# A change to a kernel

A Trainium2 kernel in raw Bass for eight cores. Each change is traced through the code before it is run; then its result is given, and at the end why.

## The inputs

From the reference program:

~~~python
D_MODEL = 1024
BATCH = 1
SEQ = 512
DEPTH = 1
N_META = 16
EPS = 1e-6
NEG_INF = -1e30
FOX_HEADS = 8
FOX_HEAD_DIM = 64
FOX_BLOCK = 128
FOX_W = FOX_HEADS * FOX_HEAD_DIM
GDN_HEADS = 8
GDN_HEAD_DIM = 128
GDN_CHUNK = 64
GDN_CONV = 4
GDN_W = GDN_HEADS * GDN_HEAD_DIM
N_BRANCH = 2
D_FF = 2816
FFN_CONV = 3
IN_SIZES = [FOX_W, FOX_W, FOX_W, FOX_HEADS,
            GDN_W, GDN_W, GDN_W, GDN_HEADS, GDN_HEADS,
            GDN_W,
            N_BRANCH * D_MODEL]
D_IN = int(sum(IN_SIZES))
IN_SPLIT = [int(c) for c in np.cumsum(IN_SIZES)[:-1]]
kernel_name = "hybrid_fox_gdn_convffn_trunk"
_drawn_inputs = setup_inputs
def setup_inputs(seed: int = 0) -> dict:
    key = jax.random.key(seed)
    ks = jax.random.split(key, 20)
    f32 = jnp.float32
    def nrm(k, shape, scale):
        return jax.random.normal(k, shape, f32) * scale
    dt = jnp.exp(jax.random.uniform(ks[7], (DEPTH, GDN_HEADS), f32, np.log(1e-3), np.log(1e-1)))
    return {
        "x": nrm(ks[0], (BATCH, SEQ, D_MODEL), 1.0),
        "meta_tokens": nrm(ks[1], (N_META, D_MODEL), 1.0),
        "norm1_g": 1.0 + nrm(ks[2], (DEPTH, D_MODEL), 0.02),
        "w_in": nrm(ks[3], (DEPTH, D_MODEL, D_IN), D_MODEL ** -0.5),
        "fox_f_bias": 2.0 + nrm(ks[4], (DEPTH, FOX_HEADS), 0.5),
        "fox_q_norm_g": 1.0 + nrm(ks[5], (DEPTH, FOX_HEAD_DIM), 0.02),
        "fox_k_norm_g": 1.0 + nrm(ks[6], (DEPTH, FOX_HEAD_DIM), 0.02),
        "gdn_conv_w": nrm(ks[8], (DEPTH, GDN_CONV, 3 * GDN_W), GDN_CONV ** -0.5),
        "gdn_a_log": jnp.log(jax.random.uniform(ks[9], (DEPTH, GDN_HEADS), f32, 1.0, 16.0)),
        "gdn_dt_bias": jnp.log(jnp.expm1(dt)),
        "gdn_norm_g": 1.0 + nrm(ks[10], (DEPTH, GDN_HEAD_DIM), 0.02),
        "w_branch_a": nrm(ks[11], (DEPTH, FOX_W, D_MODEL), FOX_W ** -0.5),
        "w_branch_b": nrm(ks[12], (DEPTH, GDN_W, D_MODEL), GDN_W ** -0.5),
        "w_out": nrm(ks[13], (DEPTH, D_MODEL, D_MODEL), D_MODEL ** -0.5),
        "norm2_g": 1.0 + nrm(ks[14], (DEPTH, D_MODEL), 0.02),
        "w_up": nrm(ks[15], (DEPTH, D_MODEL, 2 * D_FF), D_MODEL ** -0.5),
        "ffn_conv_w": nrm(ks[16], (DEPTH, FFN_CONV, 2 * D_FF), FFN_CONV ** -0.5),
        "w_down": nrm(ks[17], (DEPTH, D_FF, D_MODEL), D_FF ** -0.5),
    }
def setup_inputs(seed=0):
    import zlib
    import numpy as np
    out = dict(_drawn_inputs(seed))
    spreads = {}
    factors = {'norm1_g': 4.06,
     'fox_q_norm_g': 8.0,
     'fox_k_norm_g': 8.0,
     'gdn_norm_g': 7.487,
     'norm2_g': 12.74}
    for name, (base, spread) in spreads.items():
        noise = np.random.default_rng([zlib.crc32(name.encode()), seed]).standard_normal(out[name].shape)
        drawn = base * np.exp(spread * noise) if base else spread * noise
        out[name] = __import__('jax').numpy.asarray(drawn.astype(out[name].dtype))
    for name, factor in factors.items():
        out[name] = (out[name] * factor).astype(out[name].dtype)
    return out
~~~

## The kernel

This version passes the check below. Parts that the changes do not touch are left out, as marked.

~~~python
from contextlib import ExitStack
import numpy as np
import concourse.bass as bass
import concourse.mybir as mybir
F32 = mybir.dt.float32
F32R = mybir.dt.float32r
ACT = mybir.ActivationFunctionType
ALU = mybir.AluOpType
AX = mybir.AxisListType
P = 128
CORES = 8
D = 1024
SEQ = 512
N_META = 16
L = SEQ + N_META
HL = L // 2
T = 88
NT = L // T
KD = D // P
EPS = 1e-6
FOX_HEADS, FOX_DIM = 8, 64
FOX_BLOCKS = FOX_HEADS * FOX_DIM // P
HEADS, DH = 8, 128
HH = HEADS // 2
# ... lines 25 to 27 left out
OUT_TOKENS = SEQ // CORES
OWN = OUT_TOKENS + FFN_TAPS - 1
# ... lines 30 to 37 left out
UNIT = KD * P
TP = 96
ITEM = HH * T
R_F, R_B, R_G, R_END = 0, 32, 64, 96
R_GRP = 32
R_BE, S_END = 96, 128
SELECTS = HEADS
TB = 32
# ... lines 46 to 51 left out
KV = ([("k", j) for j in range(HEADS)] + [("fk", b) for b in range(FOX_BLOCKS)]
# ... lines 53 to 59 left out
POST = ([("a", n) for n in range(A_UNITS)] + [("b", j) for j in range(KD)] + [("out", j) for j in range(KD)]
        + [("up", n) for n in range(2 * FF_BLOCKS)] + [("down", n) for n in range(FF_BLOCKS)])
RING = 6
# ... lines 63 to 148 left out
def unit_loads():
    loads = [(n % RING, [u]) for n, u in enumerate(UNITS[:-len(POST)])]
    sizes = [1] * RING + [V_UNITS, M_UNITS] + [LATE_UNITS] * len(LATE_PLACES)
    left, place = list(POST), 0
    while left:
        loads.append((place, left[:sizes[place]]))
        left = left[sizes[place]:]
        place = (place + 1) % len(sizes)
    return loads
LOADS = unit_loads()
PLACE = {u: (place, i) for place, units in LOADS for i, u in enumerate(units)}
LAST_THERE = [([[]] + [units for p, units in LOADS[:n] if p == place])[-1] for n, (place, _) in enumerate(LOADS)]
NTH_LOAD = {u: sum(p == place for p, _ in LOADS[:n + 1]) for n, (place, units) in enumerate(LOADS) for u in units}
MLP = [u for u in POST if u[0] in ("up", "down")]
UP_UNITS = sum(u[0] == "up" for u in MLP)
GROUP = 4 * P
GROUP_UNITS = KD * GROUP // UNIT
# ... lines 166 to 173 stand in the diff
    for name, w in widths:
# ... lines 175 to 181 stand in the diff
                              ("fq_gain", 1), ("fk_gain", 1),
                              ("gdn_taps", GDN_TAPS * 2 * HEADS), ("q_taps", GDN_TAPS * HEADS),
                              ("ffn_taps", FFN_TAPS * 2 * FF_BLOCKS)])
def build_trunk(nc, x_t, w_small, w_units, params, consts, selects, mask, tri, tri_solved, out_t):
    ctx = ExitStack()
    with ctx:
        def sb(scope, name, shape, dt=F32):
            return scope.enter_context(nc.sbuf_tensor(name, shape, dt))
        sems = {}
        def sem(name):
            if name not in sems:
                sems[name] = ctx.enter_context(nc.semaphore(name))
            return sems[name]
        cst = sb(ctx, "cst", [P, C_COLS])
        prm = sb(ctx, "prm", [P, P_COLS])
        ones = sb(ctx, "ones", [P, P])
# ... lines 198 to 201 left out
        own_sq_flat = sb(ctx, "own_sq", [P, HEADS * OWN + OWN_PAD])
# ... lines 203 to 207 left out
        with ExitStack() as mixing:
            tok = sb(mixing, "tok", [T, NT, S_END])
            a_coef = sb(mixing, "a_coef", [R_END, 2])
            g_end = sb(mixing, "g_end", [P, HEADS, NT])
            fq = sb(mixing, "fq", [P, FOX_BLOCKS, OWN])
            q_in = sb(mixing, "q_in", [P, HEADS, Q_IN])
            q = sb(mixing, "q", [P, HEADS, OWN])
            q_g = sb(mixing, "q_g", [P, HEADS, OWN])
# ... lines 216 to 224 stand in the diff
                x_in = sb(early, "x_in", [P, KD, L])
                sq = sb(early, "sq", [P, 2, L])
                root1 = sb(early, "root1", [P, L])
                h32 = sb(early, "h32", [P, 2, L])
# ... lines 229 to 235 left out
            with ExitStack() as window:
                h_hi = sb(window, "h_hi", [P, KD, L], F32R)
                h_lo = sb(window, "h_lo", [P, KD, L], F32R)
                w_hi = sb(window, "w_hi", [P, 2, UNIT], F32R)
                w_lo = sb(window, "w_lo", [P, 2, UNIT], F32R)
                conv_in = sb(window, "conv_in", [P, 2, GDN_TAPS - 1 + L])
                work = sb(window, "work", [P, 2, L])
# ... lines 243 to 265 left out
        ob_flat = sb(ctx, "ob", [P, HEADS * OWN + OWN_PAD])
        mixed_flat = sb(ctx, "mixed", [P, KD * OWN + OWN_PAD])
        x_res = sb(ctx, "x_res", [P, KD, OWN])
        h2 = sb(ctx, "h2", [P, KD, OWN])
        r_norm2 = sb(ctx, "r_norm2", [OWN, 1])
        ff_conv = sb(ctx, "ff_conv", [P, 2, 2 * GROUP_BLOCKS, OUT_TOKENS])
        ff_tap = sb(ctx, "ff_tap", [P, 2 * GROUP_BLOCKS, OUT_TOKENS])
# ... lines 273 to 278 stand in the diff
        y_low = sb(ctx, "y_low", [OUT_TOKENS, 2, D // 2])
        ff_u = sb(ctx, "ff_u", [P, FF_BLOCKS, OUT_TOKENS])
        ff_u_parts = sb(ctx, "ff_u_parts", [P, FF_BLOCKS, 2, OUT_TOKENS], F32R)
        mlp_lo = sb(ctx, "mlp_lo", [P, MLP_SLOTS, UNIT], F32R)
        ps = ctx.enter_context(nc.psum_tensor("ps", [P, 8, 512], F32))
        v_tok = v_mem[0:TP, :].rearrange("p (t c) -> p t c", t=NT)
        st = [m_mem[0:R_END, i * L:(i + 1) * L] for i in range(4)]
# ... lines 286 to 288 left out
        UNIT_PLACES = [ring[:, i, :] for i in range(RING)] + [v_mem[:, :], m_mem[:, :]]
# ... lines 290 to 292 left out
        own_sq, fox_o = blocks_of(own_sq_flat, HEADS), blocks_of(fox_o_flat, FOX_BLOCKS)
        fq_root = own_sq[:, FOX_BLOCKS:2 * FOX_BLOCKS, :]
        ob, mixed = (blocks_of(b, KD) for b in (ob_flat, mixed_flat))
        def const(name, rows=P, cols=P):
            return cst[0:rows, CONST[name]:CONST[name] + cols]
        def param(name, i=0, rows=P):
            return prm[0:rows, PARAM[name] + i:PARAM[name] + i + 1]
        def pair(a, rows=P):
            return ps[0:rows, 2 * a:2 * a + 2, 0:HL]
        SIDE = 3
# ... lines 303 to 308 left out
        def own_pair(a, rows=P):
            return ps[0:rows, 2 * a:2 * a + 2, 0:BANK_BLOCKS * OWN]
        def own_halves(ap):
            return ap.rearrange("p (h j) t -> p h (j t)", h=2)
        def flat(ap):
# ... lines 314 to 320 stand in the diff
            return UNIT_PLACES[place][:, at:at + P]
        def wait_loaded(engine, unit):
            engine.wait_ge(sem(f"w_loaded{PLACE[unit][0]}"), 16 * NTH_LOAD[unit])
        SIDE_READY, SIDE_FREE = sem("side_ready"), sem("side_free")
        TAKEN = [sem("taken0"), sem("taken1")]
        UNIT_USED = sem("unit_used")
        def group_blocks(g):
# ... lines 328 to 334 stand in the diff
        def input_low(engine, ops, k):
            engine.wait_ge(sem("n1_hi"), k + 1)
            ops.tensor_tensor(h_lo[:, k, :], h32[:, k % 2, :], h_hi[:, k, :].bitcast(F32), ALU.subtract
                              ).then_inc(sem(f"n1_lo{k % 2}"), 1)
        def taps_over_tokens(i):
            at = PARAM["q_taps"] + i * HEADS
            return prm[:, at:at + HEADS].unsqueeze(2).broadcast_to([P, HEADS, OWN])
# ... lines 342 to 350 left out
        def solve(engine, ops, half, j):
            b, cols = lanes[half], TB - 1 - j
            product, rest = outer(half, j, j, cols), b[:, 0:j, j + 1:]
            if j == 1:
                engine.wait_ge(sem(f"lanes_loaded{half}"), 32)
                ops.memset(b.rearrange("p s t -> p (s t)")[:, ::TB + 1], -1.0).then_inc(sem(f"lane_diag{half}"), 1)
                engine.wait_ge(sem(f"lane_diag{half}"), 1)
            else:
                engine.wait_ge(sem(f"solved{half}"), j - 1)
# ... lines 360 to 362 left out
            engine.wait_ge(sem(f"outer{half}"), j)
            ops.tensor_tensor(rest, rest, product, ALU.subtract).then_inc(sem(f"solved{half}"), 1)
# ... lines 365 to 373 left out
        def inv_t_of(half, c, rows=T):
            return inv_t_wide[0:rows, half, c, 0:HH * T].rearrange("p (j t) -> p j t", j=HH)
        n_scan = (T - 1).bit_length()
        st_sum, to_end = st[1 + n_scan % 2], st[2 - n_scan % 2]
# ... lines 378 to 387 stand in the diff
                at = slice(i * KD // X_PARTS, (i + 1) * KD // X_PARTS)
                sp.dma_start(x_in[:, at, :], x_t[:, at, :]).then_inc(sem(f"x_loaded{i}"), 16)
            sp.dma_start(small_raw[:], w_small).then_inc(sem("small_loaded"), 16)
            def from_lanes(half):
# ... lines 392 to 394 left out
                sp.wait_ge(sem("kv_done"), len(KV))
# ... lines 396 to 400 left out
            for n, (place, units) in enumerate(LOADS):
# ... lines 402 to 405 left out
                for last in LAST_THERE[n]:
                    if last in MLP:
                        wait_low(sp, MLP.index(last))
                    elif last[0] == "kv":
                        sp.wait_ge(sem("w_lo"), last[1] + 1)
                    else:
                        sp.wait_ge(UNIT_USED, USED_NO[last])
# ... lines 413 to 419 left out
                sp.dma_start(there, w_units[at:at + len(units)].rearrange("u p w -> p u w")
                             ).then_inc(sem(f"w_loaded{place}"), 16)
                at += len(units)
            for part in range(2):
                sp.wait_ge(sem(f"y_ready{part}"), 1)
                sp.dma_start(out_t[:, part * D // 2:(part + 1) * D // 2], y_out[:, part, :]).then_inc(sem("stored"), 16)
            sp.wait_ge(sem("stored"), 32)
        @block.gpsimd
        def _(pool):
            pool.dma_start(prm[:], params).then_inc(sem("params_loaded"), 16)
# ... lines 430 to 437 stand in the diff
                pool.wait_ge(sem("w_hi"), u + 1)
                slot = PLACE[("kv", u)][0]
                nc.gpsimd.tensor_tensor(w_lo[:, u % 2, :], ring[:, slot, :], w_hi[:, u % 2, :].bitcast(F32),
                                        ALU.subtract).then_inc(sem("w_lo"), 1)
# ... lines 442 to 444 left out
                if u == len(KV) - 4:
                    pool.wait_ge(SIDE_FREE, SIDE_NO[("mats", HEADS - 1)] + 1)
                    pool.wait_ge(sem("decay_own"), HEADS)
                    nc.gpsimd.memset(work[:], 0.0).then_inc(sem("lanes_zeroed1"), 1)
                if u >= len(KV) - 3:
# ... lines 450 to 453 left out
                    if u < len(KV) - 1:
                        pool.wait_ge(sem("solved1"), POOL_SOLVES * (u - len(KV) + 4))
# ... lines 456 to 471 left out
        def _(pe):
# ... lines 473 to 481 left out
            def window_sums(stationary, buf, out, first=True, last=True):
                for half in range(2):
                    mm = nc.tensor.matmul(out[:, half, :], stationary, buf[:, half * HL:(half + 1) * HL],
                                          start=first, stop=last)
                return mm
# ... lines 487 to 490 left out
            def first(_):
                pe.wait_ge(sem("ones"), 1)
# ... lines 493 to 504 left out
                mm.then_inc(sem("kv_done"), 1)
            def kv(u, part):
# ... lines 507 to 512 left out
                if part == 3:
                    mm.then_inc(sem("kv_done"), 1)
# ... lines 515 to 528 left out
            def k_sum(i):
                pe.wait_ge(sem("k_sq"), i + 1)
                if i == 0:
# ... lines 532 to 538 stand in the diff
                pe.wait_ge(sem("stat_rows"), 4)
                for t in range(NT):
                    mm = nc.tensor.transpose(ps[0:T, 6 + t // 3, (t % 3) * S_END:(t % 3 + 1) * S_END],
                                             stat[:, t * T:(t + 1) * T], const("ident"))
                mm.then_inc(SIDE_READY, 1)
            def q_norm(_):
                side_use(("q_norm", 0))
                pe.wait_ge(sem("q_sq"), 1)
                for half in range(2):
                    mm = nc.tensor.matmul(own_pair(SIDE)[:, half, :], ones[:], own_halves(own_sq)[:, half, :],
                                          start=True, stop=True)
                mm.then_inc(SIDE_READY, 1)
            def fq_norm(_):
                side_use(("fq_norm", 0))
                pe.wait_ge(sem("q_sq"), 2)
# ... lines 554 to 559 stand in the diff
                mm.then_inc(SIDE_READY, 1)
            def k_norm(i):
# ... lines 562 to 589 stand in the diff
                    at = slice(t * T, (t + 1) * T)
                    mm = nc.tensor.matmul(ps[0:T, 6 + t // 3, (t % 3) * T:(t % 3 + 1) * T], k_c[:, m, at],
                                          work[:, m % 2, at], start=True, stop=True)
# ... lines 593 to 793 left out
            pe.wait_ge(sem("mixed"), 2)
            for j in range(KD):
                wait_loaded(pe, ("out", j))
# ... lines 797 to 812 stand in the diff
                pe.wait_ge(sem("n2_sq"), 2)
                for k in range(KD):
# ... lines 815 to 840 stand in the diff
                            nc.tensor.matmul(ps[0:OUT_TOKENS, 4 + j // BANK_BLOCKS, j % BANK_BLOCKS * P:
                                                (j % BANK_BLOCKS + 1) * P], x_res[:, j, FFN_TAPS - 1:], const("ident"),
                                             start=False, stop=False)
# ... lines 844 to 851 stand in the diff
                wait_loaded(act, ("kv", u))
                if u >= 2:
                    act.wait_ge(sem("kv_done"), u - 1)
                slot = PLACE[("kv", u)][0]
                nc.scalar.copy(w_hi[:, u % 2, :], ring[:, slot, :]).then_inc(sem("w_hi"), 1)
            def first(_):
# ... lines 858 to 865 left out
                nc.scalar.copy(small_hi[:], small_raw[:]).then_inc(sem("small_hi"), 1)
                for half in range(2):
                    act.wait_ge(sem("n1_sum"), half + 1)
                    nc.scalar.activation(root1[:, half * HL:(half + 1) * HL], pair(0)[:, half, :], ACT.Sqrt,
                                         bias=param("eps"), scale=1.0 / D).then_inc(sem("n1_rooted"), 1)
                for u in range(2):
                    split(u)
                for k in range(KD):
                    act.wait_ge(sem("n1_h"), k + 1)
                    nc.scalar.copy(h_own[:, k, :], h32[:, k % 2, QI0:])
                    nc.scalar.copy(h_hi[:, k, :], h32[:, k % 2, :]).then_inc(sem("n1_hi"), 1)
                act.wait_ge(sem("selects_loaded"), 16)
                nc.scalar.copy(sel_r[:], sel_raw[:]).then_inc(sem("selects"), 1)
            def gates_a(_):
# ... lines 880 to 882 left out
                nc.scalar.activation(st[2][:], st[1][:], ACT.Exp, scale=-1.0).then_inc(sem("stat_steps"), 1)
                nc.scalar.activation(st[3][R_B:R_G, :], st[0][R_B:R_G, :], ACT.Exp).then_inc(sem("beta"), 1)
                nc.scalar.activation(a_coef[:, 0:1], param("a_log", rows=R_END), ACT.Exp).then_inc(sem("coef"), 1)
                act.wait_ge(sem("stat_steps"), 2)
                nc.scalar.activation(st[1][:], st[2][:], ACT.Ln, bias=1.0).then_inc(sem("stat_steps"), 1)
            def split_rows(src, dst, base, name):
                nc.scalar.copy(dst[base:base + R_GRP, :], src).then_inc(sem(name), 1)
# ... lines 890 to 900 left out
                act.wait_ge(sem("kv_done"), u + 1)
# ... lines 902 to 930 left out
            def key_root(step, scale):
                act.wait_ge(SIDE_READY, SIDE_NO[step] + 1)
                nc.scalar.activation(halves(n_root[:]), pair(SIDE, R_GRP), ACT.Sqrt, bias=param("eps", rows=R_GRP),
                                     scale=scale).then_inc(SIDE_FREE, 1)
# ... lines 935 to 965 left out
            def q_norm(_):
                act.wait_ge(SIDE_READY, SIDE_NO[("q_norm", 0)] + 1)
                nc.scalar.activation(own_halves(own_root[:]), own_pair(SIDE), ACT.Sqrt, bias=param("q_bias"),
                                     scale=float(DH)).then_inc(SIDE_FREE, 1)
# ... lines 970 to 973 left out
            def fq_norm(_):
                act.wait_ge(SIDE_READY, SIDE_NO[("fq_norm", 0)] + 1)
                nc.scalar.activation(flat(fq_root), ps[:, 6, 0:FOX_BLOCKS * OWN], ACT.Sqrt,
                                     bias=param("fq_bias")).then_inc(SIDE_FREE, 1)
# ... lines 978 to 1001 left out
                act.wait_ge(sem("kv_done"), len(KV))
# ... lines 1003 to 1005 left out
                nc.scalar.copy(ident_r[:], const("ident", TP, OWN)).then_inc(sem("mask_r"), 1)
# ... lines 1007 to 1035 left out
            nc.scalar.copy(flat(fox_o), ps[:, 5, 0:FOX_BLOCKS * OWN]).then_inc(sem("fox_taken"), 1)
# ... lines 1037 to 1051 left out
            for n, (c, half) in enumerate(CHAINS):
# ... lines 1053 to 1057 left out
                nc.scalar.copy(flat(u_new[0:T, half, :, :]), ps[0:T, 6 + half, :]).then_inc(sem("u_new"), 1)
# ... lines 1059 to 1064 left out
            for half in range(2):
                blocks = slice(half * HH, (half + 1) * HH)
                act.wait_ge(sem("o_raw"), half + 1)
                nc.scalar.activation(own_sq[:, blocks, :], o_raw[:, blocks, :], ACT.Square).then_inc(sem("o_sq"), 1)
            for half in range(2):
                act.wait_ge(sem("o_sum"), half + 1)
                blocks = slice(half * HH, (half + 1) * HH)
                nc.scalar.activation(flat(own_root[:, blocks, :]), own_pair(0)[:, half, :], ACT.Sqrt, bias=param("eps"),
# ... lines 1073 to 1084 stand in the diff
                act.wait_ge(sem("x_gained"), half + 1)
                nc.scalar.copy(h2_hi[:, blocks, :], h2[:, blocks, :]).then_inc(sem("h2_hi"), 1)
                nc.scalar.activation(own_sq[:, blocks, :], x_res[:, blocks, :], ACT.Square).then_inc(sem("n2_sq"), 1)
            for m in range(len(MLP)):
                g, i = divmod(m, GROUP_UNITS)
                if m == 2:
# ... lines 1091 to 1106 stand in the diff
                                   ).then_inc(sem("ff_u_hi"), 1)
                if i == 1 and 0 <= g - 2 < GROUPS:
                    act.wait_ge(sem("ff_conv"), (g - 1) * CONV_STEPS)
                    if g >= 4:
                        act.wait_ge(sem("ff_u"), g - 3)
                    nc.scalar.activation(ff_silu[:, g % 2, :, :], ff_conv[:, g % 2, 0::2, :], ACT.Silu
                                         ).then_inc(sem("ff_silu"), 1)
            act.wait_ge(sem("kv_done"), len(KV) + len(MLP))
            nc.scalar.copy(y_low[:, 0, :], ps[OUT_TOKENS:P, 4, :]).then_inc(sem("y_low0"), 1)
        @block.vector
        def _(dve):
            nc.vector.memset(own_sq_flat[:, HEADS * OWN:], 0.0)
            nc.vector.memset(fox_o_flat[:, FOX_BLOCKS * OWN:], 0.0)
            nc.vector.memset(ones[:], 1.0).then_inc(sem("ones"), 1)
            def first(_):
# ... lines 1122 to 1132 left out
                nc.vector.tensor_tensor(small_lo[:], small_raw[:], small_hi[:].bitcast(F32),
                                        ALU.subtract).then_inc(sem("small_lo"), 1)
                for half in range(2):
                    there = root1[:, half * HL:(half + 1) * HL]
                    dve.wait_ge(sem("n1_rooted"), half + 1)
                    nc.vector.reciprocal(there, there).then_inc(sem("n1_inverted"), 1)
# ... lines 1139 to 1275 left out
            def q_norm(_):
                dve.wait_ge(SIDE_FREE, SIDE_NO[("q_norm", 0)] + 1)
                nc.vector.reciprocal(own_root[:], own_root[:]).then_inc(sem("q_rec"), 1)
                dve.wait_ge(sem("q_rec"), 1)
                nc.vector.tensor_tensor(q[:], q[:], own_root[:], ALU.mult).then_inc(sem("q_normed"), 1)
            def fq_norm(_):
                root = fq_root
                dve.wait_ge(SIDE_FREE, SIDE_NO[("fq_norm", 0)] + 1)
                nc.vector.reciprocal(root, root).then_inc(sem("q_rec"), 1)
# ... lines 1285 to 1291 left out
            def fk_norm(b):
                dve.wait_ge(SIDE_READY, SIDE_NO[("fk_norm", b)] + 1)
                nc.vector.scalar_tensor_tensor(halves(fk[:, b, :]), halves(fk[:, b, :]), param("fk_gain"), pair(SIDE),
                                               ALU.mult, ALU.mult).then_inc(SIDE_FREE, 1)
            def head_g(m):
# ... lines 1297 to 1299 left out
                nc.vector.tensor_tensor(chunks(decay[:]),
                                        chunks(tok[:, :, m:m + 1].broadcast_to([T, NT, T])),
                                        tiles_of(pair(SIDE, T), T), ALU.subtract).then_inc(SIDE_FREE, 1)
# ... lines 1303 to 1306 left out
            def mats(m):
# ... lines 1308 to 1311 left out
                nc.vector.tensor_tensor(chunks(m_t[:, m // HH, :, m % HH, :]), tiles_of(pair(SIDE, T), T), chunks(decay[:]),
                                        ALU.mult).then_inc(SIDE_FREE, 1)
                nc.vector.tensor_tensor(decay_own[:, m, :], decay[:, NT - 1, OWN_IN_CHUNK:],
# ... lines 1315 to 1321 stand in the diff
                dve.wait_ge(SIDE_READY, SIDE_NO[("aqk", 0)] + 1)
                dve.wait_ge(sem("decay_own"), HEADS)
                nc.vector.tensor_tensor(own_halves(a_t[:]), own_pair(SIDE, T), own_halves(decay_own[:]), ALU.mult
                                        ).then_inc(sem("a_t"), 1)
                nc.vector.tensor_tensor(q_g[:], q[:], e_own, ALU.mult).then_inc(sem("q_g"), 1)
                dve.wait_ge(sem("a_t"), 1)
                nc.vector.sem_inc(SIDE_FREE, 1)
            def fox_in(_):
                dve.wait_ge(sem("kv_done"), len(KV))
                nc.vector.memset(mask_r[64:TP, :].bitcast(F32), 0.0).then_inc(sem("zeroed"), 1)
# ... lines 1332 to 1334 left out
                for side in range(2):
                    rows = slice(side * FOX_DIM, (side + 1) * FOX_DIM)
                    nc.vector.tensor_copy(fq_head[rows, side::2, :], fq[rows, :, :]).then_inc(sem("fq_head"), 1)
# ... lines 1338 to 1345 left out
            def take_solved(half):
# ... lines 1347 to 1349 left out
                nc.vector.scalar_tensor_tensor(blocks, blocks, -1.0, mask, ALU.mult, ALU.mult).then_inc(sem("x_t"), 1)
# ... lines 1351 to 1399 left out
            def take_block(n, which):
# ... lines 1401 to 1409 left out
                scale = tok[:, c, row + half * HH:row + (half + 1) * HH].unsqueeze(2).broadcast_to([T, HH, DH])
# ... lines 1411 to 1454 left out
            for half in range(2):
                blocks = slice(half * HH, (half + 1) * HH)
                dve.wait_ge(sem("o_rooted"), half + 1)
                nc.vector.reciprocal(own_root[:, blocks, :], own_root[:, blocks, :]).then_inc(sem("o_normed"), 1)
                dve.wait_ge(sem("o_normed"), 2 * half + 1)
                nc.vector.scalar_tensor_tensor(o_raw[:, blocks, :], o_raw[:, blocks, :], param("gdn_norm"),
                                               own_root[:, blocks, :], ALU.mult, ALU.mult).then_inc(sem("o_normed"), 1)
# ... lines 1462 to 1469 left out
            for half in range(2):
                blocks = slice(half * HH, (half + 1) * HH)
                dve.wait_ge(UNIT_USED, USED_NO[("b", (half + 1) * HH - 1)])
                nc.vector.tensor_tensor(flat(gate[1][:, blocks, :]), flat(gate[1][:, blocks, :]),
                                        ps[:, 2 + half, 0:HH * OWN], ALU.mult).then_inc(sem("gated"), 1)
                dve.wait_ge(sem("gated"), half + 2)
                nc.vector.tensor_tensor(mixed[:, blocks, :], gate[0][:, blocks, :], gate[1][:, blocks, :], ALU.add
                                        ).then_inc(sem("mixed"), 1)
# ... lines 1478 to 1484 stand in the diff
                blocks = slice(half * HH, (half + 1) * HH)
                dve.wait_ge(UNIT_USED, USED_NO[("out", (half + 1) * HH - 1)])
# ... lines 1487 to 1493 left out
                dve.wait_ge(sem("h2_hi"), half + 1)
                nc.vector.tensor_tensor(h2_lo[:, blocks, :], h2[:, blocks, :], h2_hi[:, blocks, :].bitcast(F32),
                                        ALU.subtract).then_inc(sem("h2_lo"), 1)
            def convolve(g):
# ... lines 1498 to 1504 left out
                for i in range(FFN_TAPS):
                    one = taps[:, :, i:i + 1].broadcast_to([P, blocks, OUT_TOKENS])
                    if i:
                        if i >= 2 or g:
                            dve.wait_ge(sem("ff_conv"), g * CONV_STEPS + 2 * i - 1)
                        nc.vector.tensor_tensor(ff_tap[:], src[:, :, i:i + OUT_TOKENS], one, ALU.mult
                                                ).then_inc(sem("ff_conv"), 1)
                        dve.wait_ge(sem("ff_conv"), g * CONV_STEPS + 2 * i)
                        nc.vector.tensor_tensor(total, total, ff_tap[:], ALU.add).then_inc(sem("ff_conv"), 1)
                    else:
                        nc.vector.tensor_tensor(total, src[:, :, 0:OUT_TOKENS], one, ALU.mult
                                                ).then_inc(sem("ff_conv"), 1)
# ... lines 1517 to 1526 stand in the diff
                    nc.vector.tensor_tensor(ff_u[:, group_blocks(g - 2), :], ff_silu[:, g % 2, :, :],
                                            ff_conv[:, g % 2, 1::2, :], ALU.mult).then_inc(sem("ff_u"), 1)
                if i == 2 and 0 <= g - 4 < GROUPS:
                    blocks = group_blocks(g - 4)
                    dve.wait_ge(sem("ff_u_hi"), g - 3)
# ... lines 1532 to 1539 stand in the diff
                dve.wait_ge(sem(f"y_low{part}"), 1)
                nc.vector.tensor_tensor(y_out[:, part, :], ps[0:OUT_TOKENS, 4 + part, :], y_low[:, part, :], ALU.add
                                        ).then_inc(sem(f"y_ready{part}"), 1)
def constants():
    c = np.zeros((P, C_COLS), np.float32)
# ... lines 1545 to 1560 left out
def lay_out(inputs):
# ... lines 1562 to 1570 left out
    def rows(w):
# ... lines 1572 to 1581 left out
        if kind in ("kv", "own"):
# ... lines 1583 to 1606 left out
    for at, sign in ((R_F, -1), (R_B, -1), (R_G, 1)):
# ... lines 1608 to 1635 left out
def kernel(**inputs):
# ... lines 1637 to 1641 left out
    args = [nc.dram_tensor(f"in_{k}", maps[0][f"in_{k}"].shape, mybir.dt.from_np(maps[0][f"in_{k}"].dtype),
                           kind="ExternalInput").ap() for k in names]
# ... lines 1644 to 1650 left out
~~~

## The check

Each version is built for the chip and then run in the instruction-level simulator with its race detector on. The run must end, and the outputs must be finite and agree with the reference within bounds. A version can fail by a data race, a semaphore race, a deadlock, NaN or inf, wrong values, a read of memory that it has not written, or a refusal by the build. The simulator fills memory that was never written with NaN and refuses most reads of bytes that still belong to an earlier tile.

## Change 1, to the kernel above

~~~diff
--- before.py
+++ after.py
@@ -166,8 +166,10 @@
 GROUPS = 2 * D_FF // GROUP
 GROUP_BLOCKS = GROUP // P // 2
 MLP_SLOTS = 6
-ON_POOL = [m for m in range(len(MLP)) if m % GROUP_UNITS == GROUP_UNITS - 1]
-ON_VECTOR = [m for m in range(len(MLP)) if m not in ON_POOL]
+SPLIT_MLP = [m for m, (kind, n) in enumerate(MLP) if kind == "down" or n // GROUP_UNITS % 2 == 0]
+SPLIT_NO = {m: i for i, m in enumerate(SPLIT_MLP)}
+ON_POOL = SPLIT_MLP[GROUP_UNITS - 1::GROUP_UNITS]
+ON_VECTOR = [m for m in SPLIT_MLP if m not in ON_POOL]
 USED_NO = {u: n + 1 for n, u in enumerate([u for u in UNITS if u[0] != "kv" and u not in MLP])}
 def side_by_side(widths):
     at, out = 0, {}
@@ -175,7 +177,7 @@
         out[name] = at
         at += w
     return out, at
-CONST, C_COLS = side_by_side([("ident", P), ("ones64", P), ("row_of", 2 * R_GRP), ("row_of64", 2 * R_GRP),
+CONST, C_COLS = side_by_side([("ident", P), ("ones64", P), ("row_of", R_GRP + P), ("row_of64", R_GRP + P),
                               ("incl", T), ("incl_block", TB)])
 PARAM, P_COLS = side_by_side([("norm1", KD), ("norm2", KD), ("gdn_norm", 1), ("stat_bias", 1), ("stat_sign", 1),
                               ("a_log", 1), ("eps", 1), ("q_bias", 1), ("fq_bias", 1),
@@ -216,9 +218,9 @@
             e_own = q_in[:, :, 0:OWN]
             decay_own = sb(mixing, "decay_own", [T, HEADS, OWN])
             nf_hl = sb(mixing, "nf_hl", [P, L], F32R)
-            g_hl = sb(mixing, "g_hl", [2 * R_GRP, L], F32R)
-            b_hl = sb(mixing, "b_hl", [2 * R_GRP, L], F32R)
-            n_hl = sb(mixing, "n_hl", [2 * R_GRP, L], F32R)
+            g_hl = sb(mixing, "g_hl", [P, L], F32R)
+            b_hl = sb(mixing, "b_hl", [P, L], F32R)
+            n_hl = sb(mixing, "n_hl", [P, L], F32R)
             sel_r = sb(mixing, "sel_r", [P, SELECTS, P], F32R)
             n_root = sb(mixing, "n_root", [R_GRP, L])
             with ExitStack() as early:
@@ -273,6 +275,8 @@
         ff_silu = sb(ctx, "ff_silu", [P, 2, GROUP_BLOCKS, OUT_TOKENS])
         h2_hi = sb(ctx, "h2_hi", [P, KD, OWN], F32R)
         h2_lo = sb(ctx, "h2_lo", [P, KD, OWN], F32R)
+        h2_n = sb(ctx, "h2_n", [P, KD, OWN])
+        r_rows = sb(ctx, "r_rows", [P, OWN])
         mlp_hi = sb(ctx, "mlp_hi", [P, MLP_SLOTS, UNIT], F32R)
         up_tok = sb(ctx, "up_tok", [OWN, 2, GROUP])
         y_out = sb(ctx, "y_out", [OUT_TOKENS, 2, D // 2])
@@ -314,7 +318,7 @@
             return ap.rearrange("p j t -> p (j t)")
         def row_of(n, name="row_of"):
             at = CONST[name] + R_GRP - 1 - n
-            return cst[:, at:at + R_GRP]
+            return cst[:, at:at + P]
         def unit_tile(unit, k):
             place, i = PLACE[unit]
             at = i * UNIT + k * P
@@ -328,7 +332,9 @@
             return slice(g * GROUP_BLOCKS, (g + 1) * GROUP_BLOCKS)
         CONV_STEPS = 2 * FFN_TAPS - 1
         def wait_low(engine, m):
-            if m in ON_POOL:
+            if m not in SPLIT_NO:
+                engine.wait_ge(sem("kv_done"), len(KV) + m + 1)
+            elif m in ON_POOL:
                 engine.wait_ge(sem("w_lo"), len(KV) + ON_POOL.index(m) + 1)
             else:
                 engine.wait_ge(sem("w_lo_mlp"), ON_VECTOR.index(m) + 1)
@@ -378,10 +384,11 @@
         CHAINS = [(c, half) for c in range(NT) for half in range(2)]
         block = ctx.enter_context(nc.Block())
         def split_low(engine, ops, m):
-            engine.wait_ge(sem("w_hi"), len(KV) + m + 1)
+            slot = SPLIT_NO[m] % MLP_SLOTS
+            engine.wait_ge(sem("w_hi"), len(KV) + SPLIT_NO[m] + 1)
             place, i = PLACE[MLP[m]]
-            return ops.tensor_tensor(mlp_lo[:, m % MLP_SLOTS, :], UNIT_PLACES[place][:, i * UNIT:(i + 1) * UNIT],
-                                     mlp_hi[:, m % MLP_SLOTS, :].bitcast(F32), ALU.subtract)
+            return ops.tensor_tensor(mlp_lo[:, slot, :], UNIT_PLACES[place][:, i * UNIT:(i + 1) * UNIT],
+                                     mlp_hi[:, slot, :].bitcast(F32), ALU.subtract)
         @block.sync
         def _(sp):
             for i in range(X_PARTS):
@@ -430,8 +437,11 @@
             pool.wait_ge(sem(f"x_loaded{X_PARTS - 1}"), 16)
             pool.dma_start(cst[:], consts).then_inc(sem("const_loaded"), 16)
             pool.dma_start(sel_raw[:], selects).then_inc(sem("selects_loaded"), 16)
-            nc.gpsimd.memset(v_tok[64:TP, :, :], 0.0).then_inc(sem("v_tok_zeroed"), 1)
-            pool.wait_ge(sem("v_tok_zeroed"), 1)
+            nc.gpsimd.memset(v_tok[64:TP, :, :], 0.0).then_inc(sem("pool_start"), 1)
+            pool.wait_ge(sem("pool_start"), 1)
+            for rows in (n_hl, g_hl, b_hl):
+                nc.gpsimd.memset(rows[2 * R_GRP:P, :].bitcast(F32), 0.0).then_inc(sem("pool_start"), 1)
+            pool.wait_ge(sem("pool_start"), 4)
             def solve_after(j):
                 return min(len(KV) - 3 + (j - 1) // POOL_SOLVES, len(KV) - 1)
             for u in range(len(KV)):
@@ -532,7 +542,7 @@
                     side_use(("k_root", 0))
                     pe.wait_ge(sem("const_loaded"), 16)
                 last = i == HEADS - 1
-                mm = window_sums(row_of(i), work[:, i % 2, :], pair(SIDE, R_GRP), i == 0, last)
+                mm = window_sums(row_of(i), work[:, i % 2, :], pair(SIDE), i == 0, last)
                 mm.then_inc(SIDE_READY if last else sem("k_sum"), 1)
             def tok_turn(_):
                 side_use(("tok", 0))
@@ -554,6 +564,7 @@
                 nc.tensor.matmul(ps[:, 6, 0:FOX_BLOCKS * OWN], const("ones64"), flat(own_sq[:, 0:FOX_BLOCKS, :]),
                                  start=True, stop=True).then_inc(SIDE_READY, 1)
             def spread(select, rows):
+                pe.wait_ge(sem("pool_start"), 4)
                 for half in range(2):
                     mm = nc.tensor.matmul(ps[:, 6 + half, 0:HL], select, rows[:, half * HL:(half + 1) * HL],
                                           start=True, stop=True)
@@ -562,28 +573,28 @@
                 side_use(("k_norm", i))
                 pe.wait_ge(sem("n_split"), 2)
                 pe.wait_ge(sem("selects"), 1)
-                spread(sel_r[0:2 * R_GRP, i, :], n_hl)
+                spread(sel_r[:, i, :], n_hl)
             def fk_sum(first):
                 if first == 0:
                     side_use(("fk_root", 0))
                 for b in range(first, first + 2):
                     pe.wait_ge(sem("fk_sq"), b + 1)
-                    mm = window_sums(row_of(2 * b, "row_of64"), work[:, b % 2, :], pair(SIDE, R_GRP), b == 0,
+                    mm = window_sums(row_of(2 * b, "row_of64"), work[:, b % 2, :], pair(SIDE), b == 0,
                                      b == FOX_BLOCKS - 1)
                     mm.then_inc(SIDE_READY if b == FOX_BLOCKS - 1 else sem("fk_sum"), 1)
             def fk_norm(b):
                 side_use(("fk_norm", b))
                 pe.wait_ge(sem("n_split"), 4)
                 at = 2 * b * P + P - FOX_DIM
-                spread(sel_r[0:2 * R_GRP, :, :].rearrange("p n c -> p (n c)")[:, at:at + P], n_hl)
+                spread(sel_r[:].rearrange("p n c -> p (n c)")[:, at:at + P], n_hl)
             def head_g(m):
                 side_use(("head_g", m))
                 pe.wait_ge(sem("g_split"), 2)
-                spread(sel_r[0:2 * R_GRP, m, :], g_hl)
+                spread(sel_r[:, m, :], g_hl)
             def head_b(m):
                 side_use(("head_b", m))
                 pe.wait_ge(sem("b_split"), 2)
-                spread(sel_r[0:2 * R_GRP, m, :], b_hl)
+                spread(sel_r[:, m, :], b_hl)
             def mats(m):
                 side_use(("mats", m))
                 for t in range(NT):
@@ -797,16 +808,16 @@
                 post_block(("out", j), j // BANK_BLOCKS, j % BANK_BLOCKS, mixed_flat).then_inc(UNIT_USED, 1)
             def mlp_products(out, m, x, at, first, last):
                 hi, lo = x
-                w_hi_at, w_lo_at = (w[:, m % MLP_SLOTS, at:at + GROUP] for w in (mlp_hi, mlp_lo))
+                w_hi_at, w_lo_at = (w[:, SPLIT_NO[m] % MLP_SLOTS, at:at + GROUP] for w in (mlp_hi, mlp_lo))
                 nc.tensor.matmul(out, hi, w_hi_at, start=first, stop=False)
                 nc.tensor.matmul(out, hi, w_lo_at, start=False, stop=False)
                 return nc.tensor.matmul(out, lo, w_hi_at, start=False, stop=last)
             def turn_up(g):
-                pe.wait_ge(sem("up_taken"), g + 1)
+                pe.wait_ge(sem("up_taken"), g // 2 + 1)
                 if g >= 2:
                     pe.wait_ge(sem("ff_conv"), (g - 1) * CONV_STEPS)
                 for j in range(GROUP // P):
-                    mm = nc.tensor.transpose(ps[:, 2 + g % 2, j * OWN:(j + 1) * OWN], up_tok[:, g % 2, j * P:(j + 1) * P],
+                    mm = nc.tensor.transpose(ps[:, 2 + g % 2, j * OWN:(j + 1) * OWN], up_tok[:, g // 2 % 2, j * P:(j + 1) * P],
                                              const("ident", OWN, OWN))
                 mm.then_inc(sem("up_turned"), 1)
             def second_norm():
@@ -815,26 +826,45 @@
                     mm = nc.tensor.matmul(ps[0:OWN, 6, 0:1], own_sq[:, k, :], ones[:, 0:1], start=(k == 0),
                                           stop=(k == KD - 1))
                 mm.then_inc(sem("n2_sum"), 1)
+                for k in range(KD):
+                    mm = nc.tensor.matmul(ps[:, 7, 0:OWN], ones[:], own_sq[:, k, :], start=(k == 0), stop=(k == KD - 1))
+                mm.then_inc(sem("n2_sum"), 1)
+            def up_native(m, g, i):
+                wait_loaded(pe, MLP[m])
+                pe.wait_ge(sem("n2_rooted"), 5)
+                if g >= 2:
+                    pe.wait_ge(sem("ff_conv"), (g - 1) * CONV_STEPS)
+                for kk in range(KD // GROUP_UNITS):
+                    k = i * KD // GROUP_UNITS + kk
+                    for j in range(GROUP // P):
+                        mm = nc.tensor.matmul(ps[:, 2 + g % 2, j * OWN:(j + 1) * OWN],
+                                              unit_tile(MLP[m], kk * GROUP // P + j), h2_n[:, k, :],
+                                              start=(k == 0 and j == 0),
+                                              stop=(k == KD - 1 and j == GROUP // P - 1))
+                return mm
             for m, (kind, n) in enumerate(MLP):
-                wait_low(pe, m)
+                if m in SPLIT_NO:
+                    wait_low(pe, m)
                 if m in (0, GROUP_UNITS // 2):
                     pe.wait_ge(sem("h2_lo"), 1 + m // (GROUP_UNITS // 2))
-                if kind == "up":
+                if m not in SPLIT_NO:
+                    mm = up_native(m, n // GROUP_UNITS, n % GROUP_UNITS)
+                elif kind == "up":
                     g, i = divmod(n, GROUP_UNITS)
-                    if i == 0 and g >= 2:
-                        pe.wait_ge(sem("up_taken"), g - 1)
+                    if i == 0 and g >= 4:
+                        pe.wait_ge(sem("up_taken"), g // 2 - 1)
                     for kk in range(KD // GROUP_UNITS):
                         k = i * KD // GROUP_UNITS + kk
-                        mm = mlp_products(ps[0:OWN, g % 2, :], m, (h2_hi[:, k, :], h2_lo[:, k, :]), kk * GROUP,
+                        mm = mlp_products(ps[0:OWN, g // 2 % 2, :], m, (h2_hi[:, k, :], h2_lo[:, k, :]), kk * GROUP,
                                           k == 0, k == KD - 1)
                 else:
                     pe.wait_ge(sem("ff_u_lo"), n // GROUP_BLOCKS + 1)
                     both = ff_u_parts[:, n, :, :].rearrange("p s t -> p (s t)")
                     for part in range(2):
                         cols = slice(part * GROUP, (part + 1) * GROUP)
-                        nc.tensor.matmul(ps[:, 4 + part, :], both, mlp_hi[:, m % MLP_SLOTS, cols],
+                        nc.tensor.matmul(ps[:, 4 + part, :], both, mlp_hi[:, SPLIT_NO[m] % MLP_SLOTS, cols],
                                          start=(n == 0), stop=False)
-                        mm = nc.tensor.matmul(ps[:, 4 + part, :], both, mlp_lo[:, m % MLP_SLOTS, cols],
+                        mm = nc.tensor.matmul(ps[:, 4 + part, :], both, mlp_lo[:, SPLIT_NO[m] % MLP_SLOTS, cols],
                                               start=False, stop=(n == FF_BLOCKS - 1))
                     if n == 0:
                         for j in range(KD):
@@ -844,8 +874,9 @@
                 mm.then_inc(sem("kv_done"), 1)
                 if m == 1:
                     second_norm()
-                if m % GROUP_UNITS == 0 and 1 <= m // GROUP_UNITS <= GROUPS:
-                    turn_up(m // GROUP_UNITS - 1)
+                g, i = divmod(m, GROUP_UNITS)
+                if i == 0 and g % 2 and g <= GROUPS:
+                    turn_up(g - 1)
         @block.scalar
         def _(act):
             def split(u):
@@ -1073,12 +1104,13 @@
                                      scale=1.0 / DH).then_inc(sem("o_rooted"), 1)
             def split_high(m):
                 wait_loaded(act, MLP[m])
-                if m >= MLP_SLOTS:
-                    act.wait_ge(sem("kv_done"), len(KV) + m - MLP_SLOTS + 1)
+                s = SPLIT_NO[m]
+                if s >= MLP_SLOTS:
+                    act.wait_ge(sem("kv_done"), len(KV) + SPLIT_MLP[s - MLP_SLOTS] + 1)
                 place, i = PLACE[MLP[m]]
-                nc.scalar.copy(mlp_hi[:, m % MLP_SLOTS, :], UNIT_PLACES[place][:, i * UNIT:(i + 1) * UNIT]
+                nc.scalar.copy(mlp_hi[:, s % MLP_SLOTS, :], UNIT_PLACES[place][:, i * UNIT:(i + 1) * UNIT]
                                ).then_inc(sem("w_hi"), 1)
-            for m in range(MLP_SLOTS):
+            for m in SPLIT_MLP[0:MLP_SLOTS]:
                 split_high(m)
             for half in range(2):
                 blocks = slice(half * HH, (half + 1) * HH)
@@ -1091,16 +1123,19 @@
                     act.wait_ge(sem("n2_sum"), 1)
                     nc.scalar.activation(r_norm2[:], ps[0:OWN, 6, 0:1], ACT.Sqrt, bias=param("eps", rows=OWN),
                                          scale=1.0 / D).then_inc(sem("n2_rooted"), 1)
-                if i == GROUP_UNITS - 1 and g < GROUPS:
+                    act.wait_ge(sem("n2_sum"), 2)
+                    nc.scalar.activation(r_rows[:], ps[:, 7, 0:OWN], ACT.Sqrt, bias=param("eps"), scale=1.0 / D
+                                         ).then_inc(sem("n2_rooted"), 1)
+                if i == GROUP_UNITS - 1 and g < GROUPS and g % 2 == 0:
                     act.wait_ge(sem("kv_done"), len(KV) + m + 1)
                     if g == 0:
-                        act.wait_ge(sem("n2_rooted"), 2)
-                    if g >= 2:
-                        act.wait_ge(sem("up_turned"), g - 1)
-                    nc.scalar.activation(up_tok[:, g % 2, :], ps[0:OWN, g % 2, :], ACT.Copy, scale=r_norm2[:]
+                        act.wait_ge(sem("n2_rooted"), 4)
+                    if g >= 4:
+                        act.wait_ge(sem("up_turned"), g // 2 - 1)
+                    nc.scalar.activation(up_tok[:, g // 2 % 2, :], ps[0:OWN, g // 2 % 2, :], ACT.Copy, scale=r_norm2[:]
                                          ).then_inc(sem("up_taken"), 1)
-                if m + MLP_SLOTS < len(MLP):
-                    split_high(m + MLP_SLOTS)
+                if SPLIT_NO.get(m, len(MLP)) + MLP_SLOTS < len(SPLIT_MLP):
+                    split_high(SPLIT_MLP[SPLIT_NO[m] + MLP_SLOTS])
                 if i == 2 and 0 <= g - 3 < GROUPS:
                     act.wait_ge(sem("ff_u"), g - 2)
                     nc.scalar.copy(ff_u_parts[:, group_blocks(g - 3), 0, :], ff_u[:, group_blocks(g - 3), :]
@@ -1315,7 +1350,7 @@
                                         const("incl", T, T)[:, OWN_IN_CHUNK:], ALU.mult).then_inc(sem("decay_own"), 1)
             def turn_v(b):
                 dve.wait_ge(SIDE_READY, SIDE_NO[("turn_v", b)] + 1)
-                dve.wait_ge(sem("v_tok_zeroed"), 1)
+                dve.wait_ge(sem("pool_start"), 1)
                 nc.vector.tensor_copy(chunks(v_tok[0:T, :, b * P:(b + 1) * P]),
                                       tiles_of(ps[0:T, 6:8, 0:3 * P], P)).then_inc(SIDE_FREE, 1)
             def aqk(_):
@@ -1478,7 +1513,7 @@
             def split_mlp(m):
                 if m in ON_VECTOR:
                     split_low(dve, nc.vector, m).then_inc(sem("w_lo_mlp"), 1)
-            for m in range(MLP_SLOTS):
+            for m in SPLIT_MLP[0:MLP_SLOTS]:
                 split_mlp(m)
             dve.wait_ge(sem("x_own"), 16)
             for half in range(2):
@@ -1517,10 +1552,17 @@
             for m in range(len(MLP)):
                 g, i = divmod(m, GROUP_UNITS)
                 if m == 2:
-                    dve.wait_ge(sem("n2_rooted"), 1)
+                    dve.wait_ge(sem("n2_rooted"), 2)
                     nc.vector.reciprocal(r_norm2[:], r_norm2[:]).then_inc(sem("n2_rooted"), 1)
+                    nc.vector.reciprocal(r_rows[:], r_rows[:]).then_inc(sem("n2_rooted"), 1)
+                    dve.wait_ge(sem("n2_rooted"), 4)
+                    nc.vector.tensor_tensor(h2_n[:], h2[:], r_rows[:].unsqueeze(1).broadcast_to([P, KD, OWN]), ALU.mult
+                                            ).then_inc(sem("n2_rooted"), 1)
                 if i == 1 and 1 <= g <= GROUPS:
-                    dve.wait_ge(sem("up_turned"), g)
+                    if g % 2:
+                        dve.wait_ge(sem("up_turned"), g // 2 + 1)
+                    else:
+                        dve.wait_ge(sem("kv_done"), len(KV) + g * GROUP_UNITS)
                     convolve(g - 1)
                 if i == 3 and 0 <= g - 2 < GROUPS:
                     dve.wait_ge(sem("ff_silu"), g - 1)
@@ -1532,8 +1574,8 @@
                     nc.vector.tensor_tensor(ff_u_parts[:, blocks, 1, :], ff_u[:, blocks, :],
                                             ff_u_parts[:, blocks, 0, :].bitcast(F32), ALU.subtract
                                             ).then_inc(sem("ff_u_lo"), 1)
-                if m + MLP_SLOTS < len(MLP):
-                    split_mlp(m + MLP_SLOTS)
+                if SPLIT_NO.get(m, len(MLP)) + MLP_SLOTS < len(SPLIT_MLP):
+                    split_mlp(SPLIT_MLP[SPLIT_NO[m] + MLP_SLOTS])
             dve.wait_ge(sem("kv_done"), len(KV) + len(MLP))
             nc.vector.tensor_copy(y_low[:, 1, :], ps[OUT_TOKENS:P, 5, :]).then_inc(sem("y_low1"), 1)
             for part in range(2):
~~~

### Trace

**1. Hunks in order.**
- `SPLIT_MLP`, `SPLIT_NO`, `ON_POOL`, `ON_VECTOR`: only even up groups and the downs are split.
- `row_of`, `row_of64`: 160 constant columns each; slices become 128 wide.
- `g_hl`, `b_hl`, `n_hl`: 128 partitions.
- New `h2_n` [128, 8, OWN] and `r_rows` [128, OWN].
- `wait_low`, `split_low`: `kv_done` for native units; slots by `SPLIT_NO`.
- Pool: semaphore `pool_start`, three more memsets.
- PE: wider sums in banks 6/7, full-height `spread`, `turn_up` on even groups, second sum in bank 7, `up_native` in bank 3.
- ACT: `split_high`, `r_rows`, `up_taken` on even groups.
- DVE: renamed wait, `h2_n`, new convolution waits, split lookahead.

**2. Counts.** `GROUP_UNITS` = 8·512/1024 = 4, `GROUPS` = 11, 44 up units, 22 downs, 66 in all. Even groups 0, 2, ..., 10 give 24 units, so `SPLIT_MLP` has 46 entries: 0-3, 8-11, 16-19, ..., 40-43, 44-65. `ON_POOL` takes positions 3, 7, ..., 43: 11 entries.

**3. Wider row sums.** `at = CONST[name] + R_GRP - 1 - n` with n = 0 reads columns 31..158 of 160; n = 7 reads 24..151. The slice stays inside its field. The extra output rows are sums against further columns, and `key_root` reads only `pair(SIDE, R_GRP)`, so they go unused. The constant fill is in a left-out part untouched by the diff. Output is 264 fp32 per bank, below 512. Closed.

**4. Zero rows.** Could `spread` read unwritten rows 64..127? Pool issues the `v_tok` memset (`pool_start` = 1), waits for 1, issues three memsets covering `rows[2 * R_GRP:P, :]`, and reaches 4. `spread` opens with `pe.wait_ge(sem("pool_start"), 4)`, satisfiable only when all four have completed. `sel_r` is written in full by ACT, and `k_norm` waits for `selects`. Its finite lower rows multiply zeros. The DVE wait for 1 cannot be met by another increment, since Pool holds the other memsets until then. The F32 bitcast of an F32R buffer in a memset is the same form as on `mask_r`. Closed.

**5. Second norm.** PE adds `ones` × `own_sq[:, k, :]` into `ps[:, 7, 0:OWN]`, k = 0 with start and k = 7 with stop. This yields the channel sum on every partition. OWN = 66. Bank 7's last printed reader is the `u_new` copy, ahead of the `o_raw` and `mixed` chain that PE waited for. ACT reads bank 6 after `n2_sum` 1 while PE may write bank 7: different banks, which the Trainium skill's PSUM page allows. `r_rows` is read from bank 7 after `n2_sum` 2.

**6. `n2_rooted`.** ACT raises it to 2. DVE waits for 2, issues two reciprocals (4), waits for 4, and writes `h2_n` (5). ACT at m = 3 waits for 4, and PE native waits for 5. Could a wait be met by the wrong increments? The fifth follows the fourth, and each threshold needs every earlier one. The explicit wait for 4 also covers the same-engine read-after-write that the Trainium skill's VectorE page warns about. `h2` was complete before, since `h2_hi` required `x_gained`. Both inputs are in SBUF from partition 0. Closed.

**7. Native product.** For unit i, kk = 0, 1: k = 2i + kk, tile index `kk * GROUP // P + j` = 4kk + j. Columns kk·512 + j·128 match the packing in `mlp_products`. The stationary tile is [contraction, channel] and the moving operand [contraction, 66], so the output is [channel, token] at `j * OWN`, the layout that the transposes give. Does a single start lose blocks j = 1..3? `start=(k == 0 and j == 0)` clears the whole bank's bits, the first writes of j = 1..3 overwrite, and k = 1..7 accumulate. No other start hits bank 3 until the next odd group. Column total 264. `h2_n` already contains the gain and the inverse root, so no scaling is missing.

**8. Bank 3 reuse.** g = 1: the earlier reader was the `gated` multiplication on DVE, finished before `mixed`. g = 3 waits for `ff_conv` ≥ 10, thus convolutions 0 and 1 (five steps each). g = 9 waits for 40, convolutions 0..7. DVE reads group 1 at m = 9 after `kv_done` ≥ len(KV)+8, meaning units 0..7. Its last such read, group 9 at m = 41, waits for len(KV)+40. PE does not write bank 3 while DVE reads it.

**9. Even groups.** Accumulators use bank `g // 2 % 2`: 0, 1, 0. Group 4 waits for `up_taken` 1, group 10 for 4 (groups 0, 2, 4, 6). `up_tok` uses the same parity: ACT at g = 4 waits for `up_turned` 1, at g = 10 for 4. `turn_up` runs after m = 4, 12, ..., 44 for groups 0..10, needing `up_taken` 1..6. DVE at m = 5 waits for `up_turned` 1, at m = 45 for 6: six increments exist. Bank 2 is protected by `ff_conv` of group g−2.

**10. Slots.** `split_high` for position s ≥ 6 waits for `kv_done` of `SPLIT_MLP[s - 6]`, the previous user of slot s % 6. `split_low` waits for `w_hi` of the same s, so `mlp_lo` inherits that ordering. PE reads by `SPLIT_NO[m] % MLP_SLOTS`. Initial splits are positions 0..5. Position 45 is reached from position 39. Pool's loop is left out; `ON_POOL` and the `w_lo` index agree.

**11. Source overwrites.** SP waits through `wait_low`. Native units now use `kv_done` through m + 1, so the last matmul read precedes the reload. Split units use the low subtraction, itself after the high copy. Native reads begin with `wait_loaded`.

**12. Deadlock by lookahead?** ACT at m = 3 waits for position 9, unit 17; at m = 10 for position 12, unit 24; the gap reaches 14. If unit 24's place still held a native unit past 12, PE would need `turn_up(2)`, which needs ACT at m = 11: a cycle. The load round comprises six ring units, v (3072 columns from `v_tok`, three units), m, and the late places. With m and late totalling about 11 or more, unit 24's previous occupant is at most about 24 − 20 + 5 = 9, and PE reaches 9 without that transpose. Exact late sizes are left out, so this stays a residual risk. The initial load of units 8 and 9 displaces only branch/out units at such a distance.

**13. Cross-engine cycle at group boundaries.** PE m = 4 needs `n2_rooted` 5 from DVE m = 2; DVE m = 0, 1 need `w_hi` from ACT m = 0, 1, needing only `kv_done` 1, 2. Then `turn_up(0)` needs ACT m = 3, which runs `up_taken` before `split_high`. PE m = 12 needs the convolution of DVE m = 9. PE m = 44 with `turn_up(10)` needs ACT m = 43. PE m = 64 needs `ff_u_lo` 11 from DVE m = 58. No cycle.

**14. Space.** Post-mixing growth is 2112 + 264 + 768 = 3144 bytes per partition; the total cannot be formed. Overlaid addresses shift slightly, with the old owners in part unprinted. Left-out lines could wait on the old `v_tok_zeroed`; none is printed.

**15. Weighing.** No printed line yields a fault. The riskiest new access is the native write into bank 3, closed by the `ff_conv` wait before it and the `kv_done` wait before the convolution. Residual doubts are the load lookahead and the unseen space total. The forecast is a pass.

Verdict before the run: it passes the check (chance of passing: 82 in 100).

### Result

The version passed the check. It also gave the right result on a Trainium2 chip.

## Why change 1 passed

A near version failed with a semaphore race:

~~~text
SemaphoreRace: PE (I-3556) increments semaphore 205:up_turned from 1 to 2 and is not ordered after DVE (I-5728)'s wait for it >= 1, which can be met by PE (I-3525) (incremented it to 1) and also by this update: on hardware the wait may pass after either.
~~~

From that version to this one:

~~~diff
--- before.py
+++ after.py
@@ -878,6 +878,4 @@
                 if i == 0 and g % 2 and g <= GROUPS:
                     turn_up(g - 1)
-                elif i == GROUP_UNITS - 1 and g % 2 and g < GROUPS:
-                    nc.tensor.sem_inc(sem("up_turned"), 1)
         @block.scalar
         def _(act):
@@ -1134,5 +1132,5 @@
                         act.wait_ge(sem("n2_rooted"), 4)
                     if g >= 4:
-                        act.wait_ge(sem("up_turned"), g - 3)
+                        act.wait_ge(sem("up_turned"), g // 2 - 1)
                     nc.scalar.activation(up_tok[:, g // 2 % 2, :], ps[0:OWN, g // 2 % 2, :], ACT.Copy, scale=r_norm2[:]
                                          ).then_inc(sem("up_taken"), 1)
@@ -1562,5 +1560,8 @@
                                             ).then_inc(sem("n2_rooted"), 1)
                 if i == 1 and 1 <= g <= GROUPS:
-                    dve.wait_ge(sem("up_turned"), g)
+                    if g % 2:
+                        dve.wait_ge(sem("up_turned"), g // 2 + 1)
+                    else:
+                        dve.wait_ge(sem("kv_done"), len(KV) + g * GROUP_UNITS)
                     convolve(g - 1)
                 if i == 3 and 0 <= g - 2 < GROUPS:
~~~

The riskiest point is the handoff from PE to the convolution. An even group is turned by transposes, while an odd group is written directly to bank 3. Here `up_turned` rises only through `mm.then_inc(sem("up_turned"), 1)`, attached to the last transpose. DVE waits for `g // 2 + 1` after an even group. For an odd group it waits on `kv_done` at `len(KV) + g * GROUP_UNITS`, which that group's last matmul raises. The increment from 1 to 2 is also late enough: `turn_up(2)` first waits for `ff_conv` 5, which follows DVE's wait for 1.

The near version raised `up_turned` for odd groups with a bare `nc.tensor.sem_inc`. The message names PE's increment I-3556 and the transpose side's increment I-3525, either of which can meet DVE's `>= 1`. By the counts in the message, I-3525 (to 1) is the one in `turn_up(0)` after unit 4, and I-3556 (from 1 to 2) is the bare increment after unit 7. The waits printed for units 5 to 7 are for their loads and for `n2_rooted` 5, which DVE raises at m = 2, so none of them orders the bare increment after DVE's wait at m = 5. The deciding rule is in the Trainium skill's PSUM page: a sequencer instruction waits only for earlier instructions to be dispatched, so its increment can fire while matrix work is in flight. The convolution could then read group 0 before it is turned. `aqk` also uses a bare `sem_inc`, but waits for `a_t` before it. The near version on a chip: not run.

The trace in hindsight. The forecast was right. Steps 8 and 9 decided it: they count the `kv_done` and `up_turned` waits correctly, but step 9 never asks whether one `up_turned` increment can stand in for another, which is where the near version broke. Step 13 is false in "DVE m=0, 1 need `w_hi` from ACT m=0, 1": at m = 1 the lookahead is position 7, unit 11, which is in `ON_POOL`, so only m = 0 (unit 10) waits on `w_hi`. Step 12 guessed the load distance from left-out sizes, and step 14 could form no space total. The result settles that this build fits and does not deadlock. The chip run also gave the right values.

To carry over. When some producers of a counted semaphore lose the engine instruction that raised it, check that any bare sequencer increment in their place is ordered after the work that it signals, and also after each wait for a lower count or after the increments that such a wait counted. The wait should count increments attached to the instruction that writes the data, with thresholds recounted.
